# A change to a kernel

A Trainium2 kernel in Tile. Each change is traced through the code before it is run; then its result is given, and at the end why.

## The inputs

From the reference program:

~~~python
D_MODEL = 1024
BATCH = 1
SEQ = 512
DEPTH = 1
CTX_LEN = 256
GRID_W = 64
CHUNK = 64
N_DIR = 2
GLA_HEADS = 4
GLA_DK = 64
GLA_DV = 128
GLA_RANK = 16
GLA_TAU = 16.0
GLA_QK = GLA_HEADS * GLA_DK
GLA_V = GLA_HEADS * GLA_DV
GDN_HEADS = 4
GDN_DK = 128
GDN_DV = 128
GDN_QK = GDN_HEADS * GDN_DK
GDN_V = GDN_HEADS * GDN_DV
CONV_K = 3
CONV_CH = 2 * GDN_QK + GDN_V
EPS = 1e-6
SPLIT_SIZES = (GLA_QK, GLA_QK, GLA_V, GLA_V, N_DIR * GLA_RANK,
               GDN_QK, GDN_QK, GDN_V, GDN_V, N_DIR * GDN_HEADS, N_DIR * GDN_HEADS,
               2 * D_MODEL)
D_IN = sum(SPLIT_SIZES)
DEPTH_2 = 2
HEAD_DIM = 64
NSA_HEADS = 4
NSA_KV_HEADS = 1
CMP_LEN = 32
CMP_STRIDE = 16
CMP_HIDDEN = 128
SEL_BLOCK = 64
SEL_TOP = 16
NSA_WINDOW = 512
MLA_HEADS = 4
MLA_Q_RANK = 256
MLA_KV_RANK = 128
MLA_NOPE = 64
MLA_ROPE = 32
MLA_V = 64
ROPE_THETA = 10000.0
SWA_HEADS = 8
SWA_KV_HEADS = 1
SWA_WINDOW = 128
REL_BUCKETS = 32
REL_MAX_DIST = 512
N_BIAS_HEADS = NSA_HEADS + SWA_HEADS
NEG = -1e30
def setup_inputs(seed=0):
    out = dict(first_inputs(seed))
    for name, value in second_inputs(seed + 1).items():
        if name != "x":
            out[name + "_2"] = value
    return out
def setup_inputs(seed=0):
    import zlib
    import numpy as np
    out = dict(_drawn_inputs(seed))
    spreads = {}
    factors = {'c_ctx': 2.693,
     'gla_ub': 5.999,
     'gla_onorm': 4.464,
     'gdn_onorm': 4.427,
     'b_gate': 4.251,
     'mla_q_norm_2': 3.016,
     'swa_sinks_2': 6.147}
    for name, (base, spread) in spreads.items():
        noise = np.random.default_rng([zlib.crc32(name.encode()), seed]).standard_normal(out[name].shape)
        drawn = base * np.exp(spread * noise) if base else spread * noise
        out[name] = __import__('jax').numpy.asarray(drawn.astype(out[name].dtype))
    for name, factor in factors.items():
        out[name] = (out[name] * factor).astype(out[name].dtype)
    return out
~~~

## The kernel

This version passes the check below. Parts that the changes do not touch are left out, as marked.

~~~python
import math
from contextlib import ExitStack
from itertools import zip_longest
import numpy as np
import concourse.bass as bass
import concourse.tile as tile
from concourse import mybir
F32 = mybir.dt.float32
F32R = mybir.dt.float32r
I32 = mybir.dt.int32
AF = mybir.ActivationFunctionType
ALU = mybir.AluOpType
AX = mybir.AxisListType
PSUM = bass.MemoryType.PSUM
DRAM = bass.MemoryType.DRAM
P = 128
D = 1024
KT = D // P
T = 512
TC = 256
TA = T + TC
NT = T // P
NTC = TC // P
EPS = 1e-6
NEG = -1e30
X0 = TC
def const_tables():
    c = {}
    s, t = np.arange(P)[:, None], np.arange(64)[None, :]
    m = s % 64
    c["mx_f"] = np.where(t < m, 0.0, -NEG)
    c["mx_b"] = np.where(t > m, 0.0, -NEG)
    c["mn_f"] = np.where(m <= t, 0.0, NEG)
    c["mn_b"] = np.where(m >= t, 0.0, NEG)
    t = np.arange(P)[None, :]
    c["blk2"] = m // 32 == np.arange(2)[None]
    return {k: np.ascontiguousarray(v, np.float32) for k, v in c.items()}
def const_tables_gla():
    c = {}
    s, t = np.arange(P)[:, None], np.arange(P)[None, :]
    c["diag2"] = 2.0 * np.eye(P)
    for m in (64, 32, 16, 8, 4, 2, 1):
        c[f"gl{m}"] = (s // (2 * m) == t // (2 * m)) & (s // m != t // m)
    return {k: np.ascontiguousarray(v, np.float32) for k, v in c.items()}
def const_tables_tri():
    c = {}
    s, t = np.arange(P)[:, None], np.arange(P)[None, :]
    same = s // 64 == t // 64
    c["tri_f"] = same & (s <= t)
    c["tri_b"] = same & (s >= t)
    c["tri_a"] = same
    return {k: np.ascontiguousarray(v, np.float32) for k, v in c.items()}
def t5_bucket(d):
    d = np.maximum(d, 0)
    large = 16 + (np.log(np.maximum(d, 1).astype(np.float32) / np.float32(16))
                  / np.float32(math.log(512 / 16)) * np.float32(16)).astype(np.int32)
    return np.where(d < 16, d, np.minimum(large, 31))
# ... lines 58 to 80 left out
def packed(tables):
    at, n = {}, 0
    for name, v in tables.items():
        at[name] = (n, v.shape[1])
        n += v.shape[1]
    return at, n
TABLES = (const_tables(), *const_tables_2(), const_tables_gla(), const_tables_tri())
BANKS = {
    "sb": "CC", "mm": "A", "sm": "EBBE", "cm0": "ACCC", "cm1": "CCC", "tr": "D", "f": "B", "b": "C", "o": "DD",
    "g": "EE", "st": "EBCCDE", "s": "B", "ot": "C", "oo": "DE", "nv": "AA", "nk": "DC", "nc": "BDACEE",
    "nq": "B", "ng": "AAACE", "lq": "A", "lk": "A", "gb": "AABBCCDE", "sq": "A", "mp": "BA", "gp": "A",
    "lx": "AE", "ly": "B", "gt": "BD", "fa": "A", "fb": "A", "fc": "A", "mt": "BBDD", "ga": "A", "sn": "BBE",
    "on": "C", "no": "D", "sc": "ED", "oc": "EAE", "sl": "B", "ol": "C", "lo": "AD", "ro": "ABBADEBB"
}
class K:
    def __init__(self, tc, ins, ctx):
        self.tc, self.nc, self.ins, self.ctx = tc, tc.nc, ins, ctx
        self.n = 0
        self.flip = 0
        self.split_on = "PVV"
        self.step = 256
        self.tables = {}
        self.turn = {}
    def pool(self, name, bufs=1, space=None, stack=None, side=None):
        kw = {} if space is None else {"space": space}
        if side:
            kw["side"] = side
        return (stack or self.ctx).enter_context(self.tc.tile_pool(name=name, bufs=bufs, **kw))
    def t(self, pool, shape, dt=F32, tag=None, bufs=None):
        self.n += 1
        kw = {} if bufs is None else {"bufs": bufs}
        return pool.tile(list(shape), dt, tag=tag or f"t{self.n}", name=f"{tag or 't'}_{self.n}", **kw)
    def one(self, stack, shape, dt=F32, side=None):
        self.n += 1
        return self.t(self.pool(f"p{self.n}", stack=stack, side=side), shape, dt)
    def ps(self, name="sm"):
        self.turn[name] = self.turn.get(name, -1) + 1
        tags = BANKS[name]
        tag = tags[self.turn[name] % len(tags)]
        return self.t(self.psum, [P, 512], F32, tag=tag, bufs=1 + (tag in "ABC"))
    def load_tables(self, which, stack=None, side=None, rows=P, t=None):
        at, n = packed(TABLES[which])
        if t is None:
            t = self.t(self.pool(f"tables{which}", stack=stack, side=side), [P, n], F32)
        self.nc.sync.dma_start(t[:rows], self.ins[f"const{which}"][:rows])
        self.tables.update({name: t[:, a:a + m] for name, (a, m) in at.items()})
    def const(self, name):
        return self.tables[name]
def mm(k, out, lhsT, rhs, start=True, stop=True, **kw):
    return k.nc.tensor.matmul(out, lhsT, rhs, start=start, stop=stop, **kw)
def tr(k, out, in_):
    return k.nc.tensor.transpose(out, in_, k.ident[:in_.shape[0], :in_.shape[0]])
def flat(ap):
    names = " ".join(f"d{i}" for i in range(len(ap.shape)))
    return ap.rearrange(f"{names} -> ({names})") if len(ap.shape) > 1 else ap
def bc(ap, shape):
    return ap.to_broadcast(shape)
def split(k, raw, hi, lo):
    k.nc.scalar.copy(hi, raw)
    k.flip += 1
    eng = k.nc.gpsimd if k.split_on[k.flip % len(k.split_on)] == "P" else k.nc.vector
    eng.tensor_tensor(lo, raw, hi.bitcast(F32), op=ALU.subtract)
# ... lines 143 to 146 left out
        self.tiles = []
        gaps, at0 = [], 0
        for at, n in sorted((at, n) for _, n, at in pieces) + [(width, 0)]:
            if at > at0:
                gaps.append((at0, at))
            at0 = at + n
        for k0 in range(0, kt, self.per):
            n = min(self.per, kt - k0)
            raw = k.t(k.wpool, [P, n, width], F32, tag="wraw", bufs=k.w_bufs)
            hi, lo = home[k0 // self.per] if home else [k.t(k.wpool, [P, n, width], F32R, tag=tag, bufs=k.w_bufs)
                                                        for tag in ("whi", "wlo")]
            for g0, g1 in gaps:
                k.nc.gpsimd.memset(raw[:, :, g0:g1], 0.0)
            for col, m, at in pieces:
                k.nc.sync.dma_start(raw[:, :, at:at + m], w[:, k0:k0 + n, col:col + m])
            split(k, raw, hi, lo)
            self.tiles.append((hi, lo))
    def __call__(self, kt, c0, n):
        return [x[:, kt % self.per, c0:c0 + n] for x in self.tiles[kt // self.per]]
def three(k, out, a, b, first, last):
    (ahi, alo), (bhi, blo) = a, b
    mm(k, out, ahi, bhi, start=first, stop=False)
    mm(k, out, ahi, blo, start=False, stop=False)
    mm(k, out, alo, bhi, start=False, stop=last)
def project(k, w, h, n=T, c0=0, tag="mm", step=None):
    ps = k.ps(tag)
    h = [x if isinstance(x, list) else [x[:, kt] for kt in range(x.shape[1])] for x in h]
    m = len(h[0])
    step = step or k.step
    for a in range(0, n, step):
        b = min(a + step, n)
        for kt in range(m):
            three(k, ps[:, a:b], w(kt, c0, P), [x[kt][:, a:b] for x in h], kt == 0, kt == m - 1)
    return ps[:, :n]
def by_tokens(k, w, h, tt, n, ps):
    for kt in range(KT):
        three(k, ps[:, :n], [x[:, kt, tt * P:tt * P + P] for x in h], w(kt, 0, n), kt == 0, kt == KT - 1)
    return ps[:, :n]
def power(k, out, x, scale, eps):
    nc = k.nc
    nc.vector.tensor_scalar(out, x, scale, eps, op0=ALU.mult, op1=ALU.add)
    nc.gpsimd.tensor_tensor(out, out, k.mhalf[:out.shape[0], :out.shape[1]], op=ALU.pow)
def rms_rows(k, pool, x, n, tag):
    nc = k.nc
    junk = k.t(pool, [P, n], F32, tag="junk", bufs=2)
    ss = k.t(pool, [P, 1], F32, tag=tag + "ss", bufs=4)
    nc.scalar.activation(junk, x, AF.Square, accum_out=ss)
    r = k.t(pool, [P, 1], F32, tag=tag + "r", bufs=4)
    power(k, r, ss, 1.0 / n, EPS)
    return r
def setup(k):
    nc = k.nc
    k.cpool = k.pool("consts")
    k.dram = k.pool("dram", space=DRAM)
    k.psum = k.pool("psum", space=PSUM)
    k.wpool = k.pool("w")
    k.w_bufs = 4
    k.ident = k.t(k.cpool, [P, P], F32)
    k.mhalf = k.t(k.cpool, [P, 32], F32)
    nc.vector.memset(k.mhalf, -0.5)
    k.ones = k.t(k.cpool, [P, P], F32)
    nc.vector.memset(k.ones, 1.0)
def load_vectors(k, stack):
    nc, ins, pool = k.nc, k.ins, k.cpool
    first = [("c", "c", 8), ("c_ctx", "c_ctx", 8)]
    rows = [("b_mod", "b_mod", 24), ("norm_g", "norm_g", 8),
            ("b_gate", "b_gate", 16), ("gla_ub", "gla_ub", 4),
            ("q_norm", "mla_q_norm_2", 4), ("kv_norm", "mla_kv_norm_2", 2),
            ("gla_onorm", "gla_onorm", 1), ("gdn_onorm", "gdn_onorm", 1)]
    k.vec = {}
    tmp = k.pool("vec", stack=stack, side="right")
    def columns(names, queue):
        total = sum(n for _, _, n in names)
        st = k.t(tmp, [P, P])
        out = k.t(pool, [P, total])
        a = 0
        for name, src, n in names:
            queue.dma_start(st[a:a + n], flat(ins[src]).rearrange("(b p) -> b p", p=P))
            k.vec[name] = out[:, a:a + n]
            a += n
        ps = k.ps("st")
        tr(k, ps[:, :total], st[:total])
        nc.vector.tensor_copy(out, ps[:, :total])
        return out
    nc.scalar.dma_start(k.ident, ins["ident"])
    k.vec["cc"] = columns(first, nc.scalar)
    yield
    k.conv = columns([("conv", "gdn_conv", 108)], nc.gpsimd).rearrange("p (a b) -> p a b", b=12)
    columns(rows, nc.gpsimd)
    k.bgate2 = k.t(pool, [P, 16])
    nc.vector.tensor_scalar(k.bgate2, k.vec["b_gate"], 0.5, None, op0=ALU.mult)
    yield
def modulate(k, hx, hc, lhs, tab, tri, room):
    nc, ins = k.nc, k.ins
    V, A, G = nc.vector, nc.scalar, nc.gpsimd
    room = [r.rearrange("p a b c -> p (a b c)")[:, i:i + D] for r in room for i in range(0, r[0].size(), D)]
    with ExitStack() as es:
        vectors = load_vectors(k, es)
        next(vectors)
        pre = k.pool("pre", stack=es, side="right")
        xres = k.t(pre, [P, NT, D], F32)
        cres = k.t(pre, [P, NTC, D], F32)
        for dst, src, n in ((cres, ins["ctx"][0], NTC), (xres, ins["x"][0], NT)):
            for a in range(0, n, 2):
                nc.scalar.dma_start(dst[:, a:a + 2], src[a * P:(a + 2) * P].rearrange("(t p) d -> p t d", p=P))
        xT = k.t(pre, [P, KT, T], F32)
        cT = k.t(pre, [P, KT, TC], F32)
        sc = k.t(pre, [P, 16], F32)
        A.activation(sc, k.vec["cc"], AF.Tanh, scale=0.5)
        V.scalar_tensor_tensor(sc, sc, 1.0, k.vec["cc"], op0=ALU.add, op1=ALU.mult)
        wide = k.t(pre, [P, KT, 32], F32)
        G.memset(wide, 0.0)
        V.tensor_scalar(wide[:, :, 0:2], sc.rearrange("p (v kt) -> p kt v", v=2), 0.5, None, op0=ALU.mult)
        G.tensor_copy(lhs, wide[:, :, 0:2])
        next(vectors)
        mod = [(k.ps("mm")) for _ in range(2)]
        for j in range(2):
            for kt in range(0, KT, 2):
                for u in range(2):
                    w = room[(8 * j + kt + u) % len(room)].rearrange("p (a n) -> p a n", a=2)
                    c = u * D + 512 * j
                    nc.sync.dma_start(w, ins["w_mod"][0, kt * P:(kt + 2) * P, c:c + 512].rearrange("(a p) n -> p a n", p=P))
                    for a in range(2):
                        mm(k, mod[j][32 * u:32 * u + 32], wide[:, kt + a], w[:, a], kt + a == 0, kt + a == KT - 1)
        k.load_tables(4, t=tri)
        k.load_tables(0, t=tab)
        for src, n, dst in ((cres, NTC, cT), (xres, NT, xT)):
            for tt in range(n):
                r = rms_rows(k, pre, src[:, tt], D, "x")
                V.tensor_scalar(src[:, tt], src[:, tt], r, None, op0=ALU.mult)
            for kt in range(KT):
                ps = k.ps("st")
                for tt in range(n):
                    tr(k, ps[:, tt * P:(tt + 1) * P], src[:, tt, kt * P:(kt + 1) * P])
                (V.tensor_copy if kt % 2 else A.copy)(dst[:, kt], ps[:, :n * P])
        for j in range(2):
            modsb = k.t(pre, [64, 512], F32)
            V.tensor_copy(modsb, mod[j][:64])
            ps = k.ps("st")
            for b in range(4):
                tr(k, ps[:, b * 64:(b + 1) * 64], modsb[:, b * P:(b + 1) * P])
            half = ps[:, :256].rearrange("p (b u r) -> p u b r", b=4, u=2)
            bmod = k.vec["b_mod"][:, :16].rearrange("p (u b) -> p u b", u=2)[:, :, 4 * j:4 * j + 4]
            cols = k.t(pre, [P, 2, 2, 4], F32)
            for v in range(2):
                V.tensor_tensor(cols[:, v], half[:, :, :, v], bmod, op=ALU.add)
                V.scalar_tensor_tensor(cols[:, v, 1], cols[:, v, 1], 1.0, k.vec["norm_g"][:, 4 * j:4 * j + 4],
                                       op0=ALU.add, op1=ALU.mult)
            for v, src, (hi, lo) in ((1, cT, hc), (0, xT, hx)):
                for b in range(4):
                    kt = 4 * j + b
                    shift, scale = (cols[:, v, u, b:b + 1] for u in range(2))
                    A.activation(hi[:, kt], src[:, kt], AF.Identity, scale=scale, bias=shift)
                    V.tensor_scalar(src[:, kt], src[:, kt], scale, shift, op0=ALU.mult, op1=ALU.add)
                    (G if v or b == 3 else V).tensor_tensor(lo[:, kt], src[:, kt], hi[:, kt].bitcast(F32), op=ALU.subtract)
def silu2(k, out, x, tmp=None):
    tmp = out if tmp is None else tmp
    k.nc.scalar.activation(tmp, x, AF.Tanh, scale=0.5)
    k.nc.vector.scalar_tensor_tensor(out, tmp, 1.0, x, op0=ALU.add, op1=ALU.mult)
def first_block(k, es):
    spill = {n: k.t(k.dram, [m, P, T], F32) for n, m in (("ma", 8), ("bg", 4), ("mb", 8))}
    spill["gt"] = k.t(k.dram, [2, 512], F32)
    win = k.ins["w_in"][0]
    em = ExitStack()
    with ExitStack() as e0:
        rq = k.t(k.cpool, [P, NT, 4], F32)
        op = k.pool("o", stack=e0, side="right")
        with ExitStack() as e1:
            hx = [k.one(e1, [P, KT, T], F32R) for _ in range(2)]
            big = k.pool("fb", stack=e1)
            tab = k.t(big, [P, packed(TABLES[0])[1]])
            s = {"kn": k.t(big, [P, 6, 4, P], F32), "v": k.t(big, [P, 6, 4, P], F32),
                 "kc": k.t(big, [P, 4, TC], F32), "kq": k.t(big, [P, 4, 8, P], F32), "rq": rq}
            oa = k.t(op, [P, NT, 4, P], F32, tag="o", bufs=1)
            with ExitStack() as e2:
                hc = [k.one(e2, [P, KT, TC], F32R) for _ in range(2)]
                tri = k.one(e2, [P, 3 * P])
                lhs = k.t(big, [P, KT, 2], F32)
                modulate(k, hx, hc, lhs, tab, tri, [s[n] for n in ("kn", "v", "kq")])
                with ExitStack() as e3:
                    bias_rows(k, e3)
                cp = k.pool("conv", stack=e2)
                with ExitStack() as e3:
                    k.load_tables(3, e3, side="right")
                    lp = k.pool("gla", stack=e3, side="right")
                    gates = small_block(k, big, lp, win, hx, hc)
                    gla(k, lp, win, hx, hc, gates, oa, 0)
                    convs(k, cp, win, hx, hc, 0, s)
                    gla(k, lp, win, hx, hc, gates, oa, 1)
                convs(k, cp, win, hx, hc, 1, s)
            gp = k.pool("gdnp", stack=e0, side="right")
            gc = k.pool("gdnc", stack=e1, side="right")
            fp = k.pool("fill", stack=e1)
            ya = [k.one(e1, [P, 4, T], F32R) for _ in range(2)]
            k.split_on = "VP"
            gla_out(k, fp, win, hx, oa, ya)
            ob = k.t(op, [P, NT, 4, P], F32, tag="o", bufs=1)
            Ls = [k.t(gp, [P, 4, 6, 64], F32, tag="L", bufs=2) for _ in range(2)]
            AT = [gdn_scores(k, gp, gates, pp, s, Ls) for pp in range(2)]
            TT = [gdn_inverses(k, gp, gc, gates, d, Ls[d]) for d in range(2)]
            gdn_chains(k, gp, gc, gates, s, TT, AT, ob)
            residual_gate(k, gp, fp, lhs, spill)
            gdn_gates(k, fp, win, hx, spill)
            yb = gdn_gated(k, gp, gc, ob, rq, spill)
            fillers(k, fp, win, hx, ya, spill)
        k.h = [k.one(es, [P, KT, T], F32R) for _ in range(2)]
        x = k.t(k.pool("x", stack=es), [P, NT, D], F32)
        k.lpool = k.pool("layer", stack=es)
        k.nc.sync.dma_start(x, k.ins["x"][0].rearrange("(t p) d -> p t d", p=P))
        k.split_on = "V"
        finish = merge(k, em, yb, spill, x)
    finish()
    k.split_on = "PV"
    em.close()
    return x
def residual_gate(k, early, pool, lhs, spill):
    nc = k.nc
    V = nc.vector
    acc = k.t(early, [P, 2, T], F32, tag="X", bufs=1)
    for kt in range(KT):
        for j in range(2):
            w = k.t(k.wpool, [P, 512], F32, tag="wraw", bufs=k.w_bufs)
            nc.sync.dma_start(w, k.ins["w_mod"][0, kt * P:(kt + 1) * P, 2 * D + 512 * j:2 * D + 512 * j + 512])
            c = lhs[:, kt, 0:1]
            if kt == 0:
                V.tensor_scalar(acc[:, j], w, c, None, op0=ALU.mult)
            else:
                V.scalar_tensor_tensor(acc[:, j], w, c, acc[:, j], op0=ALU.mult, op1=ALU.add)
    ps = k.ps("mm")
    y, bias = (k.t(pool, [P, T], F32, tag="fill", bufs=2) for _ in range(2))
    for j in range(2):
        one = slice(32 * j, 32 * j + 1)
        mm(k, ps[one], k.ones[:, 0:1], acc[:, j])
        nc.sync.dma_start(bias[one], k.ins["b_mod"][0:1, 2 * D + 512 * j:2 * D + 512 * j + 512])
        V.tensor_tensor(y[one], ps[one], bias[one], op=ALU.add)
        nc.sync.dma_start(spill["gt"][j:j + 1], y[one])
def gdn_gates(k, pool, win, hx, spill):
    nc = k.nc
    for b in range(4):
        y = k.t(pool, [P, T], F32, tag="fill", bufs=2)
        silu2(k, y, project(k, Weights(k, win, [(3104 + P * b, P, 0)]), hx, T, tag="fa"))
        nc.sync.dma_start(spill["bg"][b], y)
def fillers(k, pool, win, hx, ya, spill):
    nc = k.nc
    for b in range(16):
        y = k.t(pool, [P, T], F32, tag="fill", bufs=2)
        ps = project(k, Weights(k, win, [(3632 + P * b, P, 0)]), hx, T, tag="fb")
        nc.scalar.activation(y, ps, AF.Tanh, bias=k.bgate2[:, b:b + 1], scale=0.5)
        if b < 8:
            if b % 2 == 0:
                w = Weights(k, k.ins["w_gla_out"][0], [(P * b, 256, 0)], kt=4, width=256)
            ps = project(k, w, ya, T, b % 2 * P, tag="fc")
            nc.vector.scalar_tensor_tensor(y, y, 1.0, ps, op0=ALU.add, op1=ALU.mult)
            nc.sync.dma_start(spill["ma"][b], y)
        else:
            nc.sync.dma_start(spill["mb"][b - 8], y)
def rows_out(k, mT, src, home, done, after=None):
    w = Weights(k, src, [(0, 512, 0)], width=512)
    ps = [k.ps("ro") for _ in range(NT)]
    for tt in range(NT):
        by_tokens(k, w, mT, tt, 512, ps[tt])
    w = Weights(k, src, [(512, 512, 0)], width=512, home=[[x[:, None] for x in h] for h in home])
    for tt in range(NT):
        done(tt, 0, ps[tt])
    for tt in range(NT + 1):
        if tt < NT:
            ps = k.ps("ro")
            by_tokens(k, w, mT, tt, 512, ps)
        if tt and after:
            after(tt - 1)
        if tt < NT:
            done(tt, 512, ps)
def gdn_gated(k, pool, small, ob, rq, spill):
    nc = k.nc
    V, A, G = nc.vector, nc.scalar, nc.gpsimd
    out = {}
    for half in (1, 0):
        hi = k.t(pool, [P, 1536], F32R, tag="L", bufs=2)[:, :D].rearrange("p (h n) -> p h n", h=4)
        lo = k.t(pool, [P, 4, 256], F32R, tag=("lt", "X")[half], bufs=1)
        ys = k.t(pool, [P, 6, 256], F32, tag=("TT", "row")[half], bufs=2 - half)[:, :4]
        nc.sync.dma_start(ys, spill["bg"][:, :, 256 * half:256 * half + 256].rearrange("h p n -> p h n"))
        for i in (2, 3) if half else (1, 0):
            ss, r2 = (k.t(small, [P, 4], F32, tag=tag, bufs=2) for tag in ("oss", "or2"))
            V.tensor_tensor(r2, rq[:, i], rq[:, i], op=ALU.mult)
            for h in range(4):
                junk = k.t(small, [P, 256], F32, tag="Y", bufs=2)[:, :P]
                A.activation(junk, ob[:, i, h], AF.Square, accum_out=ss[:, h:h + 1])
            V.tensor_tensor(ss, ss, r2, op=ALU.mult)
            power(k, ss, ss, 1.0 / P, EPS)
            V.tensor_tensor(ss, ss, rq[:, i], op=ALU.mult)
            V.tensor_tensor(ob[:, i], ob[:, i], bc(ss[:, :, None], [P, 4, P]), op=ALU.mult)
        for pp in range(2):
            heads = slice(2 * pp, 2 * pp + 2)
            ps = k.ps("mt")
            for n in range(4):
                tr(k, ps[:, n * P:(n + 1) * P], ob[:, 2 * half + n % 2, 2 * pp + n // 2])
            y4, p4 = (x.rearrange("p (n u j) -> p n u j", u=2, j=64)
                      for x in (ys[:, heads].rearrange("p h n -> p (h n)"), ps))
            for u in range(2):
                V.scalar_tensor_tensor(y4[:, :, u], p4[:, :, 1 - u], k.vec["gdn_onorm"][:, 0:1], y4[:, :, u],
                                       op0=ALU.mult, op1=ALU.mult)
            split(k, ys[:, heads], hi[:, heads], lo[:, heads])
        out[half] = hi, lo
    return out
def merge(k, es, yb, spill, x):
    nc, ins = k.nc, k.ins
    V, A, G = nc.vector, nc.scalar, nc.gpsimd
    mT = k.h
    gt, fg = (k.one(es, [P, D]) for _ in range(2))
    pool = k.pool("merge", stack=es)
    nc.scalar.dma_start(gt, flat(spill["gt"]).partition_broadcast(P))
    nc.scalar.dma_start(fg, ins["final_g"].partition_broadcast(P))
    norm_pre = vector_row(k, "norm_pre_2", 0)
    for half in (1, 0):
        ns = slice(256 * half, 256 * half + 256)
        for b in range(0, KT, 2):
            w = Weights(k, ins["w_gdn_out"][0], [(P * b, 256, 0)], kt=4, width=256)
            g, m = (k.t(pool, [P, 2, 256], F32, tag=tag, bufs=4) for tag in "gm")
            nc.sync.dma_start(g, spill["mb"][b:b + 2, :, ns].rearrange("b p n -> p b n"))
            nc.sync.dma_start(m, spill["ma"][b:b + 2, :, ns].rearrange("b p n -> p b n"))
            ps = k.ps("mp").rearrange("p (b n) -> p b n", b=2)
            for u in range(2):
                for kt in range(4):
                    three(k, ps[:, u], w(kt, u * P, P), [y[:, kt] for y in yb[half]], kt == 0, kt == 3)
            V.scalar_tensor_tensor(g, g, 1.0, ps, op0=ALU.add, op1=ALU.mult)
            G.tensor_tensor(m, m, g, op=ALU.add)
            split(k, m, mT[0][:, b:b + 2, ns], mT[1][:, b:b + 2, ns])
    def finish():
        wr = k.pool("wr", stack=es, side="right")
        home = [[k.t(wr, [P, T], F32R) for _ in range(2)] for _ in range(KT)]
        sq = k.t(pool, [P, NT, 2], F32)
        def done(tt, c, ps):
            t = k.t(pool, [P, T], F32, tag="g", bufs=4)
            V.scalar_tensor_tensor(t, ps, 0.25, gt[:, c:c + T], op0=ALU.mult, op1=ALU.mult)
            xs = x[:, tt, c:c + T]
            (V if c else G).tensor_tensor(xs, xs, t, op=ALU.add)
            A.activation(t, xs, AF.Square, accum_out=sq[:, tt, c // T:c // T + 1])
            if c:
                r = k.t(pool, [P, 1], F32, tag="mr", bufs=4)
                V.tensor_reduce(r, sq[:, tt], op=ALU.add, axis=AX.X)
                power(k, r, r, 1.0 / D, EPS)
                V.scalar_tensor_tensor(x[:, tt], x[:, tt], r, fg, op0=ALU.mult, op1=ALU.mult)
        rows_out(k, mT, ins["w_o"][0], home, done, lambda tt: to_features(k, x, norm_pre, k.h, tt))
    return finish
def gla_out(k, pool, win, hx, oa, ya):
    nc = k.nc
    V, A, G = nc.vector, nc.scalar, nc.gpsimd
    junk = k.t(pool, [P, T], F32, tag="fill", bufs=2)[:, :P]
    ss = k.t(pool, [P, 16], F32)
    for i in range(16):
        A.activation(junk, oa[:, i // 4, i % 4], AF.Square, accum_out=ss[:, i:i + 1])
    power(k, ss, ss, 1.0 / P, EPS)
    for i in range(NT):
        V.tensor_tensor(oa[:, i], oa[:, i], bc(ss[:, 4 * i:4 * i + 4, None], [P, 4, P]), op=ALU.mult)
    for h in range(4):
        y = k.t(pool, [P, T], F32, tag="fill", bufs=2)
        silu2(k, y, project(k, Weights(k, win, [(1024 + P * h, P, 0)]), hx, T, tag="gp"))
        ps = k.ps("gt")
        for i in range(NT):
            tr(k, ps[:, i * P:(i + 1) * P], oa[:, i, h])
        V.scalar_tensor_tensor(y, ps, k.vec["gla_onorm"][:, 0:1], y, op0=ALU.mult, op1=ALU.mult)
        split(k, y, ya[0][:, h], ya[1][:, h])
def softplus_tail(k, u, e):
    nc = k.nc
    for a, b in zip(u, e):
        nc.vector.scalar_tensor_tensor(b, a, -1.0, a, op0=ALU.mult, op1=ALU.max)
    for b in e:
        nc.scalar.activation(b, b, AF.Exp, scale=-1.0)
    for b in e:
        nc.scalar.activation(b, b, AF.Ln, bias=1.0)
def small_block(k, pool, lpool, win, hx, hc):
    nc, ins = k.nc, k.ins
    V, A, G = nc.vector, nc.scalar, nc.gpsimd
    g = {}
    w = Weights(k, win, [(1536, 32, 0), (3616, 16, 32)])
    sm = k.t(lpool, [48, TA], F32)
    pc = project(k, w, hc, TC, tag="sb")
    A.copy(sm[:, :X0], pc[:48])
    px = project(k, w, hx, T, tag="sb", step=512)
    A.copy(sm[:, X0:], px[:48])
    g["alr"] = sm[:32]
    up = k.t(lpool, [32, 512], F32)
    G.memset(up, 0.0)
    for d in range(2):
        nc.scalar.dma_start(up[16 * d:16 * d + 16, 256 * d:256 * d + 256], ins["gla_up"][0, d])
    g["up"] = up
    dtb = k.t(pool, [P, 2, 8], F32)
    for r, name in enumerate(("gdn_dt_bias", "gdn_a_log")):
        nc.scalar.dma_start(dtb[:, r], flat(ins[name]).partition_broadcast(P))
    ps = k.ps()
    pv = ps[:, :6 * 48].rearrange("p (t c) -> p t c", c=48)
    for t in range(6):
        tr(k, pv[:, t], sm[:, t * P:(t + 1) * P])
    beta = k.t(pool, [P, 6, 8], F32)
    A.activation(beta, pv[:, :, 32:40], AF.Tanh, scale=0.5)
    V.tensor_scalar(beta, beta, 0.5, 0.5, op0=ALU.mult, op1=ALU.add)
    g["beta"] = beta
    u = k.t(pool, [P, 6, 8], F32)
    V.tensor_tensor(u, pv[:, :, 40:48], bc(dtb[:, 0:1], [P, 6, 8]), op=ALU.add)
    e = k.t(pool, [P, 6, 8], F32)
    softplus_tail(k, [u], [e])
    V.scalar_tensor_tensor(u, u, 0.0, e, op0=ALU.max, op1=ALU.add)
    A.activation(dtb[:, 1], dtb[:, 1], AF.Exp)
    V.scalar_tensor_tensor(u, u, -1.0, bc(dtb[:, 1:2], [P, 6, 8]), op0=ALU.mult, op1=ALU.mult)
    uf = u.rearrange("p a b -> p (a b)")
    ps = k.ps()
    tot = ps[:, 0:48].rearrange("p (a b) -> p a b", b=8)
    mm(k, ps[:, 0:48], k.const("tri_a"), uf)
    mm(k, ps[:, 48:96], k.const("tri_f"), uf)
    mm(k, ps[:, 96:144], k.const("tri_b"), uf)
    ps2 = k.ps()
    mm(k, ps[:, 144:192], k.ones[:64], uf[:64])
    mm(k, ps2[:, :48], k.ones[64:], uf[64:])
    gam = k.t(pool, [P, 6, 8], F32)
    for d in range(2):
        V.tensor_copy(gam[:, :, 4 * d:4 * d + 4],
                      ps[:, 48 + 48 * d:96 + 48 * d].rearrange("p (a b) -> p a b", b=8)[:, :, 4 * d:4 * d + 4])
    g["gam"] = gam
    ekl = k.t(pool, [P, 6, 8], F32)
    V.tensor_tensor(ekl, tot, gam, op=ALU.subtract)
    V.tensor_scalar(ekl, ekl, 0.0, None, op0=ALU.min)
    A.activation(ekl, ekl, AF.Exp)
    g["ekl"] = ekl
    neg = k.t(pool, [P, 6, 8], F32)
    A.activation(neg, gam, AF.Exp)
    swap = k.t(pool, [P, 6, 8], F32)
    for u in range(2):
        G.tensor_copy(swap[64 - 64 * u:128 - 64 * u], neg[64 * u:64 * u + 64])
    g["swap"] = swap
    V.tensor_scalar(neg, neg, -1.0, None, op0=ALU.mult)
    g["neg"] = neg
    egl = k.t(pool, [P, 2, 6, 8], F32)
    A.activation(egl[:, 0].rearrange("p a b -> p (a b)"), ps[:, 144:192], AF.Exp)
    A.activation(egl[:, 1].rearrange("p a b -> p (a b)"), ps2[:, :48], AF.Exp)
    g["egl"] = egl
    gT = k.t(lpool, [P, TA], F32, tag="a3", bufs=2)[:8]
    for a, n in ((0, 4), (4, 2)):
        ps = k.ps()
        for t in range(n):
            tr(k, ps[:8, t * P:(t + 1) * P], gam[:, a + t])
        V.tensor_copy(gT[:, a * P:(a + n) * P], ps[:8, :n * P])
    g["rows"] = k.t(k.dram, [2, 8, 6, 64], F32)
    for u in range(2):
        nc.sync.dma_start(g["rows"][u], gT.rearrange("p (t u j) -> p u t j", u=2, j=64)[:, u])
    return g
def gla(k, pool, win, hx, hc, g, oa, b):
    nc, ins = k.nc, k.ins
    V, A, G = nc.vector, nc.scalar, nc.gpsimd
# ... lines 595 to 614 left out
    A.copy(kT[:, :X0], project(k, w, hc, TC, tag="ga"))
    A.copy(kT[:, X0:], project(k, w, hx, T, tag="ga", step=512 if b == 0 else 256))
    w = Weights(k, win, [(P * b, P, 0)])
    qT = k.t(pool, [P, T], F32, tag="aqT", bufs=1)
    A.activation(qT, project(k, w, hx, T, tag="ga", step=512 if b == 0 else 256), AF.Copy, scale=0.125)
    v = k.t(pool, [P, 6, 2, P], F32, tag="av", bufs=1)
    w = Weights(k, win, [(512 + 256 * b, 256, 0)], width=256)
    for t in range(6):
        h, tt = (hc, t) if t < 2 else (hx, t - 2)
        A.copy(v[:, t].rearrange("p h e -> p (h e)"), by_tokens(k, w, h, tt, 256, k.ps("ga")[:, :256]))
    kh = []
# ... lines 626 to 636 left out
        tiles = (0, 1, 2, 3, 4) if d == 0 else (1, 0, 5, 4, 3)
# ... lines 638 to 650 left out
        ht, tiles = kh[d]
# ... lines 652 to 721 left out
def conv_block(k, pool, win, hx, hc, blk, y, out, bank):
    nc = k.nc
    V, A, G = nc.vector, nc.scalar, nc.gpsimd
    w = Weights(k, win, [(1568 + P * blk, P, 0)])
    if hc is not None:
# ... lines 727 to 730 left out
        A.copy(pad[:, 1:TC + 1], project(k, w, hc, TC, tag=bank))
        acc = y[:, :X0]
        for j in (1, 0, 2):
            s = k.conv[:, 3 + j, blk:blk + 1]
            if j == 1:
                V.tensor_scalar(acc, pad[:, j:j + TC], s, None, op0=ALU.mult)
            else:
                V.scalar_tensor_tensor(acc, pad[:, j:j + TC], s, acc, op0=ALU.mult, op1=ALU.add)
        silu2(k, acc, acc, th[:, :X0])
    pad = k.t(pool, [P, 10, 66], F32, tag="xpad", bufs=2)
    G.memset(pad[:, 0:1], 0.0)
    G.memset(pad[:, 9:10], 0.0)
    G.memset(pad[:, 1:9, 0:1], 0.0)
    G.memset(pad[:, 1:9, 65:66], 0.0)
    ps = project(k, w, hx, T, tag=bank).rearrange("p (r c) -> p r c", c=64)
    A.copy(pad[:, 1:9, 1:65], ps)
    def tap(j):
        return pad[:, j // 3:j // 3 + 8, j % 3:j % 3 + 64], k.conv[:, j, blk:blk + 1]
    acc = y[:, -T:].rearrange("p (r c) -> p r c", c=64)
    part = k.t(pool, [P, T], F32, tag="th", bufs=1).rearrange("p (r c) -> p r c", c=64)
    A.activation(acc, ps, AF.Copy, scale=tap(4)[1])
    for n, j in enumerate((0, 1, 2)):
        src, c = tap(j)
# ... lines 754 to 762 left out
    for j in (3, 5, 6, 7, 8):
        src, c = tap(j)
        V.scalar_tensor_tensor(acc, src, c, acc, op0=ALU.mult, op1=ALU.add)
    V.tensor_tensor(acc, acc, part, op=ALU.add)
    a, b = y[:, -T:], k.t(pool, [P, T], F32, tag="th", bufs=1)
    if out is not None:
        a, b = (z.rearrange("p (t i) -> p t i", i=P) for z in (a, b))
    silu2(k, a if out is None else out, a, b)
def by_tile(ap):
    return ap.rearrange("p (t a) (b j) -> p t (a b) j", a=2, b=2)
def convs(k, pool, win, hx, hc, pp, s):
    nc = k.nc
    V, A, G = nc.vector, nc.scalar, nc.gpsimd
    kn, v, kc, kq, rq = (s[n] for n in ("kn", "v", "kc", "kq", "rq"))
    for hd in (2 * pp, 2 * pp + 1):
        y = k.t(pool, [P, TA], F32, tag="y", bufs=2)
        conv_block(k, pool, win, hx, hc, 4 + hd, y, None, f"cm{pp}")
        rk = k.t(pool, [P, 6], F32, tag="rk", bufs=2)
        for a, n in ((0, 2), (2, 4)):
# ... lines 782 to 798 left out
    for hd in (2 * pp, 2 * pp + 1):
        y = k.t(pool, [P, TA], F32, tag="y", bufs=2)
        conv_block(k, pool, win, hx, hc, 8 + hd, y, None, f"cm{pp}")
        for a, n in ((0, 2), (2, 4)):
            ps = k.ps("tr")
# ... lines 804 to 806 left out
    for hd in (2 * pp, 2 * pp + 1):
        y = k.t(pool, [P, TA], F32, tag="y", bufs=2)
        q = by_tile(kq[:, hd])[:, :, 1:3].rearrange("p t u j -> p t (u j)")
        conv_block(k, pool, win, hx, None, hd, y[:, :T], q, f"cm{pp}")
        ps = k.ps("tr")
        for t in range(NT):
# ... lines 813 to 820 left out
def gdn_scores(k, pool, g, pp, s, Ls):
    nc = k.nc
    V, A, G = nc.vector, nc.scalar, nc.gpsimd
    kc, kq = s["kc"], s["kq"]
    def part(u):
        return slice(64 * u, 64 * u + 64)
    hv = "p (h t j) -> p h t j"
    rows = k.t(pool, [P, 2, 2, 6, 64], F32, tag="row", bufs=1)
    for d in range(2):
        for u in range(2):
            nc.sync.dma_start(rows[part(u), d].rearrange("p h t j -> p (h t j)"),
                              flat(g["rows"][u, 4 * d + 2 * pp:4 * d + 2 * pp + 2]).partition_broadcast(64))
    KK = k.t(pool, [P, 2, 6, 64], F32, tag="KK", bufs=1)
    KQ = k.t(pool, [P, 2, 4, 64], F32, tag="KQ", bufs=1)
    tag = "g" if pp == 0 else "tr"
    ps = k.ps(tag)
    pv = ps[:, :256].rearrange(hv, h=2, t=2)
    for h in range(2):
        for c in range(4):
            kk = kc[:, 2 * pp + h, 64 * c:64 * c + 64]
            mm(k, pv[part(c % 2), h, c // 2], kk, kk)
    A.copy(KK[:, :, :2], pv)
    for tp in range(2):
        ps = k.ps(tag)
        pv = ps.rearrange(hv, h=2, t=2)
        for h in range(2):
            for t in range(2):
                for u in range(2):
                    c = kq[:, 2 * pp + h, 4 * tp + 2 * t + u]
                    mm(k, pv[part(u), h, t], c[:, 64 * u:64 * u + 64], c)
        for u in range(2):
            A.copy(KK[part(u), :, 2 + 2 * tp:4 + 2 * tp], pv[part(u), :, :, 64 * u:64 * u + 64])
            V.tensor_copy(KQ[part(u), :, 2 * tp:2 * tp + 2], pv[part(u), :, :, 64 - 64 * u:128 - 64 * u])
    AT = k.t(pool, [P, 2, 2, 4, 64], F32, tag="AT", bufs=2)
    def each(name, d):
        return bc(g[name][:, :, 4 * d + 2 * pp:4 * d + 2 * pp + 2].rearrange("p t h -> p h t")[:, :, :, None],
                  [P, 2, 6, 64])
    for d in range(2):
        row = rows[:, d]
        V.tensor_tensor(row, row, each("gam", d), op=ALU.subtract)
        L = Ls[d][:, 2 * pp:2 * pp + 2]
        V.tensor_tensor(L.rearrange("p h t j -> p (h t) j"), row.rearrange("p h t j -> p (h t) j"),
                        bc(k.const("mx_" + "fb"[d])[:, None], [P, 12, 64]), op=ALU.max)
        A.activation(L, L, AF.Exp, scale=-1.0)
        G.tensor_tensor(L, L, each("beta", d), op=ALU.mult)
        V.tensor_tensor(L, L, KK, op=ALU.mult)
        V.tensor_tensor(AT[:, d], row[:, :, 2:], bc(k.const("mn_" + "fb"[d])[:, None, None], [P, 2, 4, 64]), op=ALU.min)
        A.activation(AT[:, d], AT[:, d], AF.Exp)
        G.tensor_tensor(AT[:, d], AT[:, d], KQ, op=ALU.mult)
    return AT
def gdn_inverses(k, pool, late, g, d, L):
    nc = k.nc
    V, A, G = nc.vector, nc.scalar, nc.gpsimd
    tags = ("g", "f") if d == 0 else ("tr", "g")
    at = [0]
    def ps_():
        at[0] += 1
        return k.ps(tags[at[0] % len(tags)])
    quarters = [slice(32 * q, 32 * q + 32) for q in range(4)]
    diag = k.t(late, [P, 32, 32], F32, tag="diag", bufs=1)
    G.memset(diag[:, 24:], 0.0)
    for q, ps in enumerate(quarters):
        A.copy(diag[ps, :24], L.rearrange("p h t j -> p (h t) j")[ps, :, 32 * (q % 2):32 * (q % 2) + 32])
    lt = k.t(pool, [P, 32, 32], F32, tag="lt", bufs=1)
    V.transpose(lt.rearrange("p i j -> p j i") if d == 0 else lt, diag.rearrange("p n j -> p j n"))
    X = k.t(pool, [P, 32, 32], F32, tag="X", bufs=1)
    o = k.t(late, [P, 256], F32, tag="Y", bufs=2)
    G.memset(X, 0.0)
    G.memset(X.rearrange("p i j -> p (i j)")[:, ::33], 1.0)
    for j in range(31):
        n = 31 - j
        p = o[:, :n * (j + 1)].rearrange("p (i j) -> p i j", j=j + 1)
        V.tensor_tensor(p, bc(lt[:, j + 1:, j:j + 1], [P, n, j + 1]), bc(X[:, j:j + 1, :j + 1], [P, n, j + 1]),
                        op=ALU.mult)
        V.tensor_tensor(X[:, j + 1:, :j + 1], X[:, j + 1:, :j + 1], p, op=ALU.subtract)
    turned = [k.t(pool, [P, 32, 32], F32, tag=tag, bufs=1) for tag in ("lt", "row")]
    for w in (1, 0):
        src = X if w == (1 - d) else X.rearrange("p i j -> p j i")
        V.transpose(turned[1 - w].rearrange("p n j -> p j n"), src)
    cmp = [turned[1 - w][:, :24] for w in range(2)]
    beta = g["beta"][:, :, 4 * d:4 * d + 4].rearrange("p t h -> p h t")
    bm = k.t(late, [P, 24, 2], F32, tag="bm", bufs=2)
    G.tensor_tensor(bm.rearrange("p (h t) b -> p h t b", h=4), bc(beta[:, :, :, None], [P, 4, 6, 2]),
                    bc(k.const("blk2")[:, None, None, :], [P, 4, 6, 2]), op=ALU.mult)
    TT = k.t(pool, [P, 4, 6, 64], F32, tag="TT", bufs=2)
    G.tensor_tensor(TT.rearrange("p h t (b j) -> p (h t) b j", b=2), bc(cmp[1][:, :, None, :], [P, 24, 2, 32]),
                    bc(bm[:, :, :, None], [P, 24, 2, 32]), op=ALU.mult)
    jb, ib = (0, 1) if d == 0 else (1, 0)
    rows_j, rows_i = ([quarters[2 * u + b] for u in range(2)] for b in (jb, ib))
    Ln = L.rearrange("p h t j -> p (h t) j")
    for pp in range(2):
        yps, d2 = (ps_()[:, :384].rearrange("p (n j) -> p n j", j=32) for _ in range(2))
        Y = k.t(late, [P, 12, 32], F32, tag="Yt", bufs=2)
        for n in range(12):
            for u in range(2):
                mm(k, yps[rows_j[u], n], Ln[rows_i[u], 12 * pp + n, 32 * jb:32 * jb + 32], cmp[1][rows_i[u], 12 * pp + n])
        for ps in rows_j:
            A.mul(Y[ps], yps[ps], -1.0)
        for n in range(12):
            for u in range(2):
                mm(k, d2[rows_j[u], n], cmp[0][rows_j[u], 12 * pp + n], Y[rows_j[u], n])
        heads = slice(2 * pp, 2 * pp + 2)
        for ps in rows_j:
            V.tensor_tensor(TT[ps, heads, :, 32 * ib:32 * ib + 32], d2[ps].rearrange("p (h t) j -> p h t j", h=2),
                            bc(beta[ps, heads, :, None], [32, 2, 6, 32]), op=ALU.mult)
    return TT
def gdn_chains(k, early, pool, g, s, TTs, ATs, ob):
    nc = k.nc
    V, A, G = nc.vector, nc.scalar, nc.gpsimd
# ... lines 930 to 932 left out
    turn = {(0, name): [k.t(pool, [P, 2, P], F32) for _ in range(2)] for name in "fb"}
    kk, kv = (k.t(early, [P, n, 2, P], F32, tag=tag, bufs=1) for n, tag in ((3, "KK"), (2, "KQ")))
    turn[1, "f"] = [kk[:, 0], kk[:, 1]]
    turn[1, "b"] = [kv[:, 0], kv[:, 1]]
    def two(ps):
        return ps[:, :2 * P].rearrange("p (h e) -> p h e", h=2)
    def chunk(pp, step, d, name):
        TT, AT = TTs[d], ATs[pp]
# ... lines 941 to 949 left out
        if step > 0:
            S = state[pp, name]
# ... lines 952 to 1010 left out
def second_block(k, x, out):
    k.step = 512
    with ExitStack() as es:
        k.load_tables(1, es)
        bias, sbias = load_bias(k, k.pool("bias", stack=es))
        pool = k.pool("b2", stack=es)
        k.cmp = [k.t(pool, [P, P], F32) for _ in range(NT)]
        for t in k.cmp:
            k.nc.gpsimd.memset(t, 0.0)
        for l in range(2):
            layer(k, pool, l, x, bias, sbias, out if l == 1 else None)
def bias_rows(k, es):
# ... lines 1023 to 1026 left out
    nc.scalar.dma_start(rb, ins["rel_bias_2"])
    lhs = k.t(tp, [33, 12], F32)
    nc.vector.memset(lhs, 1.0)
    ps = k.ps()
    tr(k, ps[:32, :12], rb)
    nc.vector.tensor_copy(lhs[:32], ps[:32, :12])
    k.bias_dram = []
    for name, h0, nh, width in (("hot", 0, 4, T), ("hots", 4, 8, 256)):
        n = width + P
        row = k.t(tp, [8, T + P], F32)
        for a in range(0, n, 512):
            m = min(512, n - a)
            ps = k.ps()
            mm(k, ps[:nh, :m], lhs[:, h0:h0 + nh], k.const(name)[:33, a:a + m])
            nc.vector.tensor_copy(row[:nh, a:a + m], ps[:nh, :m])
        flatrow = k.t(k.dram, [nh, n], F32)
# ... lines 1043 to 1047 left out
def load_bias(k, pool):
    out = []
    for many, nh, width in k.bias_dram:
        t = k.t(pool, [P, nh, width], F32)
        k.nc.sync.dma_start(t, bass.AP(tensor=many.tensor, offset=many.offset + P - 1,
                                       ap=[[width + P - 1, P], [P * (width + P), nh], [1, width]]))
        out.append(t)
    return out
def vector_row(k, name, l):
    g = k.t(k.lpool, [P, D], F32, tag=name, bufs=1)
    k.nc.scalar.dma_start(g, k.ins[name][l].partition_broadcast(P))
    return g
# ... lines 1060 to 1074 left out
def layer(k, pool, l, x, bias, sbias, out):
    nc, ins = k.nc, k.ins
    V, A, G = nc.vector, nc.scalar, nc.gpsimd
    win = ins["w_in_2"][l]
# ... lines 1079 to 1088 left out
    for n, tag, at in ((4, "aq", 0), (2, "kd", 0), (2, "kl", 0), (3, "cT", 1), (2, "cq", 1), (2, "wq", 1), (1, "wkv", 1)):
# ... lines 1090 to 1094 left out
    def done(tt, c, ps):
        V.tensor_tensor(u[tt][:, c:c + T], ps, norm_post[:, c:c + T], op=ALU.mult)
        junk = k.t(pool, [P, T], F32, tag="X", bufs=7)
        A.activation(junk, ps, AF.Square, accum_out=sq[:, tt, c // T:c // T + 1])
        if c:
            ss = k.t(pool, [P, 1], F32, tag="ss", bufs=4)
            V.tensor_reduce(ss, sq[:, tt], op=ALU.add, axis=AX.X)
            power(k, ss, ss, 1.0 / D, 4 * EPS)
            V.scalar_tensor_tensor(x[:, tt], u[tt], ss, x[:, tt], op0=ALU.mult, op1=ALU.add)
            if out is not None:
                nc.sync.dma_start(out[tt * P:(tt + 1) * P], x[:, tt])
    rows_out(k, h, ins["w_out_2"][l], home, done,
             None if out is not None else lambda tt: to_features(k, x, norm_pre, h, tt))
def rotated(k, pool, ps):
    V = k.nc.vector
    rope = k.const("rope")
    a, b = (k.t(pool, [P, T], F32, tag="w2k", bufs=2)[:96] for _ in range(2))
    V.tensor_tensor(a[64:], ps[64:96], rope[64:96], op=ALU.mult)
    V.tensor_tensor(b[64:], ps[96:], rope[96:], op=ALU.mult)
    V.tensor_tensor(a[64:], a[64:], b[64:], op=ALU.add)
    return a
def compress(k, pool, l, kv):
    nc, ins = k.nc, k.ins
    V, A, G = nc.vector, nc.scalar, nc.gpsimd
# ... lines 1119 to 1164 left out
def gate_block(k, win, h, blk, mix):
    w = Weights(k, win, [(1708 + P * blk, P, 0)])
    silu2(k, mix[blk], project(k, w, h, tag="gb"))
def gated(k, blk, o, mix):
    k.nc.vector.tensor_tensor(mix[blk], mix[blk], o, op=ALU.mult)
def stacked(k, dst, ps, u, scale):
    a, b = (slice(64 * v, 64 * v + 64) for v in (u, 1 - u))
    k.nc.scalar.activation(dst[a], ps[a], AF.Copy, scale=scale)
    k.nc.vector.scalar_tensor_tensor(dst[b], ps[a], scale, dst[a].bitcast(F32), op0=ALU.mult, op1=ALU.subtract)
def doubled(k, hi, lo, ps, u):
    a, b = (slice(64 * v, 64 * v + 64) for v in (u, 1 - u))
    for c in (a, b):
        k.nc.scalar.copy(hi[c], ps[a])
    for c in (a, b):
        k.nc.vector.tensor_tensor(lo[c], ps[a], hi[a].bitcast(F32), op=ALU.subtract)
def scores(k, pool, pairs, mask, scale, first, acc, tag="s"):
    n = pairs[0][1].shape[1]
    ps = k.ps(tag)
    for j, (qT, kT) in enumerate(pairs):
        mm(k, ps[:, :n], qT, kT, j == 0, j == len(pairs) - 1)
    X = k.t(pool, [P, T], F32, tag="X", bufs=7)
    k.nc.vector.tensor_tensor_reduce(X[:, :n], ps[:, :n], mask, scale=-scale, scalar=first, op0=ALU.add,
                                     op1=ALU.min, accum_out=acc)
    return X[:, :n]
def soft(k, X, acc, total):
    k.nc.scalar.activation(X, X, AF.Exp, bias=acc, scale=-1.0, accum_out=total)
def turned(k, pool, X, norm, tag="ot"):
    k.nc.vector.tensor_scalar(X, X, norm, None, op0=ALU.mult)
    n = X.shape[1] // P
    ps = k.ps(tag)
    for j in range(n):
        tr(k, ps[:, j * P:(j + 1) * P], X[:, j * P:(j + 1) * P])
    pt = k.t(pool, [P, T], F32, tag="pt", bufs=4)
    k.nc.scalar.copy(pt[:, :n * P], ps[:, :n * P])
    return [pt[:, j * P:(j + 1) * P] for j in range(n)]
def products(k, o, qs, terms):
    for j in range(len(terms[0])):
        for u in range(2):
            v, p = terms[u][j]
            mm(k, o[64 * u:64 * u + 64, qs], v, p, j == 0, j == len(terms[u]) - 1)
def nsa(k, pool, l, win, h, bias, mix):
    nc, ins = k.nc, k.ins
    V, A, G = nc.vector, nc.scalar, nc.gpsimd
# ... lines 1208 to 1233 left out
    for b in range(2):
        gate_block(k, win, h, b, mix)
        o = k.ps("no")
        for i in range(NT):
# ... lines 1238 to 1242 left out
            for u in range(2):
# ... lines 1244 to 1248 left out
                X = k.cmp[i][:, 64 * u:64 * u + 64]
# ... lines 1250 to 1264 left out
            ps = k.ps("on")
# ... lines 1266 to 1275 left out
def latent(k, pool, l, win, h, mix):
    nc, ins = k.nc, k.ins
    V, A, G = nc.vector, nc.scalar, nc.gpsimd
# ... lines 1279 to 1311 left out
    for b in range(2):
# ... lines 1313 to 1333 left out
        for i in range(NT):
            qs = slice(i * P, (i + 1) * P)
            terms = []
            for u in range(2):
                mx = k.t(pool, [P, 1], F32, tag="mx", bufs=6)
                sm = k.t(pool, [P, 1], F32, tag="sum", bufs=6)
                X = scores(k, pool, [(qf[:, u, qs], kf[:, u, :(i + 1) * P])],
# ... lines 1341 to 1346 left out
def sliding(k, pool, l, win, h, sbias, mix):
    nc, ins = k.nc, k.ins
    V, A, G = nc.vector, nc.scalar, nc.gpsimd
# ... lines 1350 to 1352 left out
    for g in range(2):
# ... lines 1354 to 1360 left out
        for i in range(NT):
# ... lines 1362 to 1367 left out
            for w in range(2):
                for u in range(2):
# ... lines 1370 to 1372 left out
                    X = scores(k, pool, [(qs[w][:, u, t], k.ck[0][:, ks]), (qs[w][:, u, t], k.ck[1][:, ks])],
# ... lines 1374 to 1400 left out
_NAMES = ['x', 'c', 'ctx', 'c_ctx', 'w_mod', 'b_mod', 'norm_g', 'w_in', 'gla_up', 'gla_ub', 'gla_onorm',
# ... lines 1402 to 1404 left out
def extra_inputs():
    c = {f"const{i}": np.concatenate(list(t.values()), axis=1) for i, t in enumerate(TABLES)}
    return {"ident": np.eye(P, dtype=np.float32), **c}
def body(tc, ins, out):
    with ExitStack() as es:
        k = K(tc, ins, es)
        setup(k)
        x = first_block(k, es)
        second_block(k, x, out)
def kernel(**inputs):
# ... lines 1415 to 1419 left out
    ins = {n: nc.dram_tensor(n, a.shape, mybir.dt.from_np(a.dtype), kind="ExternalInput").ap()
           for n, a in arrays.items()}
    out = nc.dram_tensor("out", (1, T, D), F32, kind="ExternalOutput").ap()
# ... lines 1423 to 1427 left out
~~~

## The check

Each version is built for the chip and then run in the instruction-level simulator with its race detector on. The run must end, and the outputs must be finite and agree with the reference within bounds. A version can fail by a data race, a semaphore race, a deadlock, NaN or inf, wrong values, a read of memory that it has not written, or a refusal by the build. The simulator fills memory that was never written with NaN and refuses most reads of bytes that still belong to an earlier tile. Tile gives a tile its slot at its first write; tiles of one tag take their slots in the order in which the code first writes them, while other ready work may be reordered; a deadlock over slots is found when the kernel is built. The race detector takes semaphore waits and drains, with what follows from them, as order. Queue order serves between TensorE's matmuls and transposes, except in the row-tile case below; on another engine it does not order a compute instruction's write after an earlier compute instruction's read, whatever the distance. It also counts as data races, when nothing orders them, two engines on one PSUM bank and 32-partition quadrant, reads included; two matmuls from different row tiles of one tiling mode into one bank and quadrant; and two Pool instructions in which different Q7 cores both read or both write the same 16 partitions, the cores being counted from each operand's start partition. A wait on an engine's compute instruction covers its earlier compute instructions. Most reads of SBUF or PSUM bytes last written under another tensor's name are refused, padding included.

## Change 1, to the kernel above

~~~diff
--- before.py
+++ after.py
@@ -345,10 +345,10 @@
             AT = [gdn_scores(k, gp, gates, pp, s, Ls) for pp in range(2)]
             TT = [gdn_inverses(k, gp, gc, gates, d, Ls[d]) for d in range(2)]
             gdn_chains(k, gp, gc, gates, s, TT, AT, ob)
-            residual_gate(k, gp, fp, lhs, spill)
+            acc = k.t(gc, [P, 2, T], F32, tag="diag", bufs=1)
             gdn_gates(k, fp, win, hx, spill)
             yb = gdn_gated(k, gp, gc, ob, rq, spill)
-            fillers(k, fp, win, hx, ya, spill)
+            fillers(k, fp, win, hx, lhs, acc, ya, spill)
         k.h = [k.one(es, [P, KT, T], F32R) for _ in range(2)]
         x = k.t(k.pool("x", stack=es), [P, NT, D], F32)
         k.lpool = k.pool("layer", stack=es)
@@ -359,10 +359,9 @@
     k.split_on = "PV"
     em.close()
     return x
-def residual_gate(k, early, pool, lhs, spill):
+def residual_gate(k, acc, pool, lhs, spill):
     nc = k.nc
     V = nc.vector
-    acc = k.t(early, [P, 2, T], F32, tag="X", bufs=1)
     for kt in range(KT):
         for j in range(2):
             w = k.t(k.wpool, [P, 512], F32, tag="wraw", bufs=k.w_bufs)
@@ -386,9 +385,11 @@
         y = k.t(pool, [P, T], F32, tag="fill", bufs=2)
         silu2(k, y, project(k, Weights(k, win, [(3104 + P * b, P, 0)]), hx, T, tag="fa"))
         nc.sync.dma_start(spill["bg"][b], y)
-def fillers(k, pool, win, hx, ya, spill):
+def fillers(k, pool, win, hx, lhs, acc, ya, spill):
     nc = k.nc
     for b in range(16):
+        if b == 12:
+            residual_gate(k, acc, pool, lhs, spill)
         y = k.t(pool, [P, T], F32, tag="fill", bufs=2)
         ps = project(k, Weights(k, win, [(3632 + P * b, P, 0)]), hx, T, tag="fb")
         nc.scalar.activation(y, ps, AF.Tanh, bias=k.bgate2[:, b:b + 1], scale=0.5)
~~~

### Trace

1. The diff, hunk by hunk.
 - Hunk 1 (`first_block`): the call `residual_gate(k, gp, fp, lhs, spill)` goes; `acc` becomes a [P, 2, 512] fp32 tile of pool `gc`, tag "diag", bufs=1; `fillers` receives `lhs` and `acc`.
 - Hunk 2 (`residual_gate`): `acc` is a parameter; the tile of pool `gp`, tag "X", bufs=1 goes.
 - Hunk 3 (`fillers`): `residual_gate` is called at the top of trip b == 12. This moves 16 "wraw" tiles, one PSUM tile "mm" (tag A), two "fill" tiles and the writes of `spill["gt"]`.

2. Tag "diag" in `gc`. `gdn_inverses(k, gp, gc, ...)` has `late` = `gc` and `diag = k.t(late, [P, 32, 32], F32, tag="diag", bufs=1)`: 1024 × 4 = 4096 bytes. `acc` is 2 × 512 × 4 = 4096 bytes with the same bufs, so the slot does not grow. Users in order of first write: diag (d=0), diag (d=1), `acc`. The last reader of each diag is `V.transpose(lt..., diag...)` inside its own call. Could that read depend on `acc`? It precedes `gdn_chains` and takes only `L`, so the slot comes free. The printed `gdn_gated` uses "oss", "or2" and "Y" in `gc`, none of them "diag". Part of `gdn_chains` is left out; it ends before `acc` is created.

3. Who writes `acc` under its new name? Trip kt=0: `V.tensor_scalar(acc[:, j], w, c, None, op0=ALU.mult)` writes all 128 partitions × 512 columns, for j=0 and j=1. Trips kt=1 to 7 read and rewrite the same half. `mm(k, ps[one], k.ones[:, 0:1], acc[:, j])` reads afterwards. No byte of the old diag is read.

4. Tag "X" in `gp` loses one user. The order was X (d=0), X (d=1), `acc`, then `lo` of half 1 (`("lt", "X")[half]`). Now `lo` follows X (d=1), whose last readers are the `turned` transposes. `lo` is [P, 4, 256] = 4096 bytes, the slot keeps its size, and a wait on `acc` is simply gone.

5. Lifetimes. `lhs` lives in `big`, `acc` in `gc`, "fill" in `fp`, all on stack `e1`; `fillers` is called inside `with ExitStack() as e1`. `lhs` has its own tag and is written once by `G.tensor_copy(lhs, wide[:, :, 0:2])`. All three are open at b == 12.

6. Tag "fill", bufs=2. Trips b=8 to 11 each write `y` by `activation`, then `dma_start(spill["mb"][b - 8], y)` frees it. `residual_gate` creates `y, bias` and holds both slots. First writes: `bias[one]` by DMA, then `y[one]` by `V.tensor_tensor`, opposite to creation order. `bias` needs one of the slots of y10 and y11, `y` the other; both are freed by stores that depend on nothing in `residual_gate`. Does the y of trip 12 take a slot in between and starve `y`? It is written later in the code, so it comes third. It takes its slot after the add at j=1 (`bias`) or the store of `spill["gt"][1:2]` (`y`). Only partitions 0 and 32 are read, each written first.

7. Tag "wraw", 4 slots. The weights `w` held across trips for "fc" end at b=7, and their raw tile is freed by `split`. At b=12 no raw tile has a pending reader in a later trip. Each of the 16 [P, 512] tiles is read by one VectorE instruction that needs `lhs` and `acc`. Tiles 0 to 3 fill the slots, tile 4 follows the read of tile 0, tile 15 that of tile 11; the weights of trip 12 follow. Shapes are unchanged.

8. PSUM. "mm", "fa", "fb" and "fc" all map to tag A, bufs = 2. `k.turn["mm"]` changes nothing since the string is the single "A". Order: fb11, mm, fb12, fb13. fb11 is freed by its `activation`; mm by the add at j=1; fb13 takes the slot of mm. That add needs `y` and `bias`, free after trips 10 and 11, so no cycle runs through fb12, whose `activation` merely comes later. The two matmuls write partitions 0 and 32 with `start=True`, both with 128 rows. The Trainium skill, PSUM, states that such a start clears bits only in the quadrants written; each group here is a single matmul, and the bank is not shared with a live tile.

9. `spill["gt"]` is written by the two stores in trip 12 and read in `merge` by `dma_start(gt, flat(spill["gt"]).partition_broadcast(P))`, traced after `fillers`. It is a tile of the DRAM pool, so the read depends on both writes, as for `spill["mb"]`. Both rows of [2, 512] are written.

10. Values. `lhs`, `w_mod` and `b_mod` are untouched by the move, and `k.flip` is not advanced by `residual_gate`.

11. Weighing. No space grows, no unwritten byte is read, and each slot wait points to earlier code. The riskiest new access is the first write of `acc` into the single "diag" slot, closed by the earlier `V.transpose` of `diag` and the full write at kt=0. The remaining risk is a slot cycle at build over "fill", which step 6 closes. The version should pass.

Verdict before the run: it passes the check (chance of passing: 88 in 100).

### Result

The version passed the check. It also gave the right result on a Trainium2 chip.

## Why change 1 passed

A near version deadlocked:

~~~text
DeadlockException: Deadlock detected!
Tile X_961_5237 (needed by I-6632, InstTensorScalarPtr from kernel.py::371) is waiting for a slot of tag 'X' of pool 'gdnp' (bufs=1); all of that tag's slots are held by X_995_5499.
Tile wraw_1160_6642 (needed by I-6643, InstDMACopy from kernel.py::368) is waiting for a slot of tag 'wraw' of pool 'w' (bufs=4); all of that tag's slots are held by wraw_1156_6630, wraw_1157_6633, wraw_1158_6636, wraw_1159_6639.
If the tiles on a line above must be live at the same time, raise bufs= for their tag or give some of them another tag.
  line 1424, in kernel: with tile.TileContext(nc, schedule_with_timeline_sim=True) as tc:
~~~

From that version to this one:

~~~diff
--- before.py
+++ after.py
@@ -346,5 +346,5 @@
             TT = [gdn_inverses(k, gp, gc, gates, d, Ls[d]) for d in range(2)]
             gdn_chains(k, gp, gc, gates, s, TT, AT, ob)
-            acc = k.t(gp, [P, 2, T], F32, tag="X", bufs=1)
+            acc = k.t(gc, [P, 2, T], F32, tag="diag", bufs=1)
             gdn_gates(k, fp, win, hx, spill)
             yb = gdn_gated(k, gp, gc, ob, rq, spill)
~~~

The risk is the single slot that `acc` needs at its first write, now in trip `b == 12` of `fillers`, after `gdn_gated`. The rule, from the message and the code: a bufs=1 slot passes on only after the holder's last use, here its last read. `acc = k.t(gc, [P, 2, T], F32, tag="diag", bufs=1)` picks a slot whose last printed holder, `diag`, is finished by the `V.transpose` in `gdn_inverses`; both tiles have 4096 bytes per partition.

The near version kept tag "X" of `gp`. There X_961_5237 (`acc`) waits for X_995_5499, which is `lo` of half 1 (`tag=("lt", "X")[half]`), the only "X" tile of `gp` created after `acc`; it is created later but written earlier. `lo` is last read in `merge` by `three(k, ps[:, u], w(kt, u * P, P), [y[:, kt] for y in yb[half]], ...)`, whose `Weights` need "wraw" slots after the 16 tiles of `residual_gate`. All four slots are held by wraw_1156_6630 to wraw_1159_6639, whose readers, from I-6632 on, all write `acc` and so wait for its slot; wraw_1160_6642 cannot load. That closes the cycle. The build found it, so no program reached a chip.

The kernel before the change also put `acc` under "X", but `residual_gate` stood before `gdn_gated`, so its `mm` released the slot before `lo` was written.

The trace in hindsight. Step 2 decided it: the "diag" slot is released inside `gdn_inverses`, and 32 × 32 × 4 = 2 × 512 × 4 = 4096 bytes. Step 4 saw that `lo` shares "X" but did not follow its life into `merge`, which is why `acc` could not share that tag's single slot with it. Step 2 rested on the left-out part of `gdn_chains` holding no long-lived "diag" tile; step 7 on the partly left-out `__init__` of `Weights`; step 9 on Tile ordering the DRAM tile `spill["gt"]`. The passed build settles the doubt over a "fill" cycle (steps 6 and 11) and the first two points; the race detector reported nothing on the third.

To carry over. When a block is moved later in a Tile kernel, place each of its bufs=1 tiles by its first write, not by its `k.t` call, and find the last read of the tile that then holds the tag. Check whether that read needs slots of another tag that the moved block fills while it waits.
